# A change to a kernel

A Trainium2 kernel in raw Bass. Each change is traced through the code before it is run; then its result is given, and at the end why.

## The inputs

From the reference program:

~~~python
D_MODEL = 2048
BATCH = 1
SEQ = 256
DEPTH = 1
CHUNK = 64
D_HGRN = D_MODEL // 2
HGRN_HEAD_DIM = 128
HGRN_HEADS = D_HGRN // HGRN_HEAD_DIM
D_POOL = D_MODEL - D_HGRN
POOL_WINDOWS = (2, 4, 8, 16)
N_POOL_GROUPS = len(POOL_WINDOWS)
POOL_GROUP_DIM = D_POOL // N_POOL_GROUPS
D_IN = 4 * D_HGRN + D_POOL
D_FF = 5632
RMS_EPS = 1e-6
kernel_name = "hymba_style_hgrn2_pool_macaron_block"
_drawn_inputs = setup_inputs
def setup_inputs(seed: int = 0) -> dict:
    key = jax.random.key(seed)
    ks = jax.random.split(key, 20)
    n = jax.random.normal
    def gain(k, d):
        return 1.0 + 0.02 * n(k, (DEPTH, d), jnp.float32)
    return {
        "x": n(ks[0], (BATCH, SEQ, D_MODEL), jnp.float32),
        "ffn1_pre_g": gain(ks[1], D_MODEL),
        "ffn1_w_gate": n(ks[2], (DEPTH, D_MODEL, D_FF), jnp.float32) * D_MODEL ** -0.5,
        "ffn1_w_up": n(ks[3], (DEPTH, D_MODEL, D_FF), jnp.float32) * D_MODEL ** -0.5,
        "ffn1_w_down": n(ks[4], (DEPTH, D_FF, D_MODEL), jnp.float32) * D_FF ** -0.5,
        "ffn1_post_g": gain(ks[5], D_MODEL),
        "mix_pre_g": gain(ks[6], D_MODEL),
        "w_in": n(ks[7], (DEPTH, D_MODEL, D_IN), jnp.float32) * D_MODEL ** -0.5,
        "hgrn_lb_logits": n(ks[8], (DEPTH + 1, D_HGRN), jnp.float32),
        "hgrn_g_norm": gain(ks[9], HGRN_HEAD_DIM),
        "w_pool": n(ks[10], (DEPTH, N_POOL_GROUPS, POOL_GROUP_DIM, POOL_GROUP_DIM), jnp.float32) * POOL_GROUP_DIM ** -0.5,
        "pool_scale": gain(ks[11], D_POOL),
        "w_out": n(ks[12], (DEPTH, D_MODEL, D_MODEL), jnp.float32) * D_MODEL ** -0.5,
        "mix_post_g": gain(ks[13], D_MODEL),
        "ffn2_pre_g": gain(ks[14], D_MODEL),
        "ffn2_w_gate": n(ks[15], (DEPTH, D_MODEL, D_FF), jnp.float32) * D_MODEL ** -0.5,
        "ffn2_w_up": n(ks[16], (DEPTH, D_MODEL, D_FF), jnp.float32) * D_MODEL ** -0.5,
        "ffn2_w_down": n(ks[17], (DEPTH, D_FF, D_MODEL), jnp.float32) * D_FF ** -0.5,
        "ffn2_post_g": gain(ks[18], D_MODEL),
    }
def setup_inputs(seed=0):
    import zlib
    import numpy as np
    out = dict(_drawn_inputs(seed))
    spreads = {}
    factors = {'ffn1_pre_g': 3.28,
     'ffn1_post_g': 4.731,
     'hgrn_g_norm': 24.148,
     'pool_scale': 18.369,
     'mix_post_g': 10.977,
     'ffn2_pre_g': 18.521,
     'ffn2_post_g': 35.168}
    for name, (base, spread) in spreads.items():
        noise = np.random.default_rng([zlib.crc32(name.encode()), seed]).standard_normal(out[name].shape)
        drawn = base * np.exp(spread * noise) if base else spread * noise
        out[name] = __import__('jax').numpy.asarray(drawn.astype(out[name].dtype))
    for name, factor in factors.items():
        out[name] = (out[name] * factor).astype(out[name].dtype)
    return out
~~~

## The kernel

This version passes the check below. Parts that the changes do not touch are left out, as marked.

~~~python
import concourse.bass as bass
from concourse import mybir
from concourse.alu_op_type import AluOpType as ALU
from contextlib import ExitStack
P = 128
SEQ, D, FF = 256, 2048, 5632
TOK = SEQ // P
KC = D // P
FC = FF // P
NT = 512
FTILES = FF // NT
DN = D // NT
DH = D // 2
HEADS = DH // P
INTILES = 5 * DH // NT
WINDOWS = (2, 4, 8, 16)
WMAX = max(WINDOWS)
# ... lines 18 to 25 stand in the diff
OUT = IN + 8 * INTILES
U2 = OUT + 2 * KC
D2 = U2 + 16 * FTILES
END = D2 + 2 * FC
G_FFN1, G_MIX, G_FFN2, LB0, LB1, PSC = 0, 16, 32, 48, 56, 64
VROWS = 72
VEARLY = G_MIX
TB = (4, 5, 6)
JUNK = 7
def build(nc, x_d, g1pre_d, w1g_d, w1u_d, w1d_d, g1post_d, mixpre_d, win_d, lb_d, gnorm_d,
# ... lines 36 to 40 left out
    AX = mybir.AxisListType
    K = 1024
    base = (nc.sbuf_base + 63) // 64 * 64
# ... lines 44 to 51 stand in the diff
    xT_lo = at("xT_lo", 168, [P, KC, SEQ], f32r)
    x = at("x", 184, [P, TOK, D])
    nat = at("nat", 200, [P, TOK, NT])
    ident = at("ident", 204, [P, P])
    vrow = at("vrow", 204.5, [P, P])
    vcol = at("vcol", 205, [P, VROWS])
    ss = at("ss", 205.5, [P, 6, TOK, DN])
    ms = at("ms", 205.75, [P, 6, TOK])
    rr = at("rr", 205.875, [P, 6, TOK])
    mhalf = at("mhalf", 206, [P, TOK * HEADS])
    lbt = at("lbt", 206.125, [P, 6, HEADS])
# ... lines 63 to 70 stand in the diff
    T = at("T", 64, [P, HEADS, SEQ])
    pooledT = at("pooledT", 64, [P, HEADS, SEQ])
# ... lines 73 to 80 left out
    S = at("S", 124, [P, HEADS, 3 * P])
# ... lines 82 to 84 left out
    with ExitStack() as ctx:
        ps = [ctx.enter_context(nc.psum_tensor(f"ps{i}", [P, NT], f32)) for i in range(8)]
        def sem(name):
            return ctx.enter_context(nc.semaphore(name))
        raw_in = [sem(f"raw_in{i}") for i in range(RAW)]
        hi_ready, lo_ready = sem("hi_ready"), sem("lo_ready")
        w_used = sem("w_used")
        x_in = [sem(f"x_in{i}") for i in range(DN)]
        vec_in, vrest_in, gain_in, mixw_in = sem("vec_in"), sem("vrest_in"), sem("gain_in"), sem("mixw_in")
        ident_ok, consts_ok = sem("ident_ok"), sem("consts_ok")
        vcol_tr, vcol_ok = sem("vcol_tr"), sem("vcol_ok")
        silu_ok, h_ok = sem("silu_ok"), sem("h_ok")
        h_tr, h_hi, h_lo = sem("h_tr"), sem("h_hi"), sem("h_lo")
        y_done, y_free, y_sq = sem("y_done"), sem("y_free"), sem("y_sq")
# ... lines 99 to 104 stand in the diff
        lev_ready, lev_done, s_last = sem("lev_ready"), sem("lev_done"), sem("s_last")
        o_done, o_sq, hms_ok, hr_ok, orn_ok = (sem(n) for n in ("o_done", "o_sq", "hms_ok", "hr_ok", "orn_ok"))
        pool_mm, pool_ev, wp_mm, yp_hi, yp_lo = (sem(n) for n in ("pool_mm", "pool_ev", "wp_mm", "yp_hi", "yp_lo"))
        yrec_ok, yr_tr, yr_hi, yr_lo = (sem(n) for n in ("yrec_ok", "yr_tr", "yr_hi", "yr_lo"))
        out_ok = sem("out_ok")
# ... lines 110 to 113 left out
        out_kc = list(range(KC // 2, KC)) + list(range(KC // 2))
        def flat(ap):
            return ap.rearrange("p a b -> p (a b)")
        @block.sync
# ... lines 118 to 125 stand in the diff
                for m, w in enumerate((wg, wu)):
                    rows = w[0].rearrange("(c p) f -> p c f", p=P)
# ... lines 128 to 135 left out
            def down(b, w, order):
                rows = w[0].rearrange("(c p) n -> p c n", p=P)
                for i in range(2):
                    for n in range(0, len(order), 2):
                        load(b + len(order) * i + n, rows[:, order[n]:order[n] + 2, 1024 * i:1024 * (i + 1)], 2)
# ... lines 141 to 151 left out
            for t in range(INTILES):
                for q in range(4):
                    load(IN + 8 * t + 2 * q, rows[:, 4 * q:4 * q + 4, in_cols[t]:in_cols[t] + NT], 4)
            down(OUT, wout_d, out_kc)
# ... lines 156 to 165 stand in the diff
            def link(ins):
                count[0] += 1
                ins.then_inc(gp, 1)
                pool.wait_ge(gp, count[0])
            link(nc.gpsimd.memset(ident[:], 0.0))
# ... lines 171 to 193 stand in the diff
                    link(nc.gpsimd.memset(band[:, wi, t:t + 1], 1.0 / (t + 1)))
                for c0, n in ((0, SEQ), (SEQ, P)):
# ... lines 196 to 201 left out
            for li, m in enumerate(LEVELS):
                link(nc.gpsimd.memset(mask[:, li, :], 1.0))
                n = P // (2 * m)
                for blk in range(2):
# ... lines 206 to 210 left out
                    if li < len(LEVELS) - 1 or blk == 0:
                        link(ins)
            ins.then_inc(consts_ok, 1)
# ... lines 214 to 231 stand in the diff
            before = []
            def square(dst, src, signal):
                if before:
                    act.wait_ge(*before[-1])
                squares[signal] += 1
                before.append((signal, squares[signal]))
                nc.scalar.activation(ps[JUNK][:], src, ACT.Square, accum_out=dst).then_inc(signal, 1)
            def x_hi_part(step, g0, s):
                act.wait_ge(x_tr, 8 * step + s + 1)
                for c in range(2):
                    k = 2 * s + c
# ... lines 243 to 297 stand in the diff
            act.wait_ge(vcol_ok, 1)
            x_hi_part(0, G_FFN1, 0)
            x_hi_part(0, G_FFN1, 1)
            for g in range(AHEAD):
# ... lines 302 to 313 stand in the diff
                if 1 <= t <= 4 and h == 4:
                    act.wait_ge(in_tr, t)
                    dst, fn = (T, ACT.Sigmoid) if t <= 2 else (qP, ACT.Copy)
                    h0 = 4 * ((t - 1) % 2)
# ... lines 318 to 331 left out
                if p == 73:
                    act.wait_ge(pool_mm, 1)
                    for c in range(2):
                        nc.scalar.activation(flat(pooledT[:, 2 * c:2 * c + 2, :]), ps[4 + c][:],
                                             ACT.Copy).then_inc(pool_ev, 1)
                if p == 76:
                    act.wait_ge(wp_mm, 1)
                    for c in range(8):
                        ins = nc.scalar.activation(yT_hi[:, 8 + c, :], ps[4 + c // 2][:, SEQ * (c % 2):SEQ * (c % 2 + 1)],
                                                   ACT.Copy, scale=vcol[:, PSC + c:PSC + c + 1])
# ... lines 342 to 353 stand in the diff
                    c0 = 0 if t < 4 else NT * (t % 2)
                    for b in range(TOK):
                        nc.scalar.activation(dst[:, b, c0:c0 + NT], ps[2 * (t % 2) + b][:],
                                             ACT.Silu if t >= 8 else ACT.Copy,
                                             scale=rr[:, 2, b:b + 1]).then_inc(nat_ok, 1)
            for i in range(2):
                for h in range(KC):
                    if i == 0 and h in (0, 4):
                        act.wait_ge(yr_tr, h // 4 + 1)
# ... lines 363 to 375 stand in the diff
            V = nc.vector
            def link(ins):
                count[0] += 1
                ins.then_inc(dv, 1)
                dve.wait_ge(dv, count[0])
            def lo(g, j=0):
                if isinstance(j, int) and g + 16 * j >= END:
                    return
                dve.wait_ge(hi_ready, j * 16 + (g + 1))
                V.tensor_tensor(wlo[:, g % RING, :], raw[:, g // 2 % RAW, 1024 * (g % 2):1024 * (g % 2 + 1)],
                                whi[:, g % RING, :].bitcast(f32), ALU.subtract).then_inc(lo_ready, 1)
            def x_lo_part(step, g0, s):
                dve.wait_ge(x_hi, 8 * step + s + 1)
                for c in range(2):
                    k = 2 * s + c
                    ins = V.scalar_tensor_tensor(out=xT_lo[:, k, :], in0=ps[TB[s % 3]][:, c * SEQ:(c + 1) * SEQ],
# ... lines 392 to 401 stand in the diff
                    V.tensor_tensor(flat(hT_lo[:, bass.ds(j * 4 + 2 * c, 2), :]), ps[4 + c][:],
# ... lines 403 to 418 stand in the diff
                    V.scalar_tensor_tensor(out=nat[:, t, :], in0=ps[2 + t][:], scalar=rr[:, k, t:t + 1],
                                           in1=nat[:, t, :], op0=ALU.mult, op1=ALU.mult).then_inc(h_ok, 1)
            def up(b):
# ... lines 422 to 466 stand in the diff
            x_lo_part(0, G_FFN1, 0)
            x_lo_part(0, G_FFN1, 1)
            for g in range(AHEAD):
                lo(g)
# ... lines 471 to 477 stand in the diff
                m = LEVELS[li]
# ... lines 479 to 485 left out
            def next_level(li):
# ... lines 487 to 491 left out
                ins = V.tensor_tensor(k[:, :, 0, :], k[:, :, 0, :], whole[1], ALU.mult)
                if li < len(LEVELS) - 1:
# ... lines 494 to 500 stand in the diff
                    link(V.tensor_tensor(tmp, vcol[:, LB0:LB0 + 8], vcol[:, LB1:LB1 + 8], ALU.max))
                    V.tensor_tensor(l0, vcol[:, LB0:LB0 + 8], tmp, ALU.subtract)
                    V.tensor_tensor(l1, vcol[:, LB1:LB1 + 8], tmp, ALU.subtract).then_inc(lb_in, 1)
# ... lines 504 to 561 left out
                if p == 77:
                    for c in range(4):
                        dve.wait_ge(yp_hi, c + 1)
                        for q in range(2):
                            n = 2 * c + q
                            ins = V.scalar_tensor_tensor(out=yT_lo[:, 8 + n, :], in0=ps[4 + c][:, SEQ * q:SEQ * (q + 1)],
                                                         scalar=vcol[:, PSC + n:PSC + n + 1],
                                                         in1=yT_hi[:, 8 + n, :].bitcast(f32),
# ... lines 570 to 576 stand in the diff
            for i in range(2):
                for h in range(KC):
                    if i == 0 and h in (0, 4):
                        for c in range(2):
                            dve.wait_ge(yr_hi, h // 2 + c + 1)
# ... lines 582 to 594 stand in the diff
            def three(bank, a_hi, a_lo, s, c0, start, stop):
                mm(bank, a_hi, whi[:, s, c0:c0 + NT], start=start, stop=False)
                mm(bank, a_hi, wlo[:, s, c0:c0 + NT], start=False, stop=False)
                return mm(bank, a_lo, whi[:, s, c0:c0 + NT], start=False, stop=stop)
            def narrow_half(g, j, n, banks, wait=None):
                pe.wait_ge(lo_ready, j * 16 + (g + 1))
                for c in range(2):
                    k = 2 * n + c
                    for t in range(TOK):
# ... lines 604 to 652 stand in the diff
                        for t in range(TOK):
# ... lines 654 to 656 left out
                    if each or c:
                        ins.then_inc(signal, 1)
            def hidden(f, j):
                pe.wait_ge(h_ok, j * 2 + (2 * FTILES * f + 2))
                if not isinstance(j, int) or j:
# ... lines 662 to 708 stand in the diff
                if 1 <= t <= 4 and h == 2:
                    pe.wait_ge(nat_ok, 2 * t)
# ... lines 711 to 768 left out
                if p == 78:
# ... lines 770 to 787 stand in the diff
_OUTS = [((1, SEQ, D), "float32")]
# ... lines 789 to 805 left out
~~~

## The check

Each version is built for the chip and then run in the instruction-level simulator with its race detector on. The run must end, and the outputs must be finite and agree with the reference within bounds. A version can fail by a data race, a semaphore race, a deadlock, NaN or inf, wrong values, a read of memory that it has not written, or a refusal by the build. The simulator fills memory that was never written with NaN and refuses most reads of bytes that still belong to an earlier tile.

## Change 1, to the kernel above

~~~diff
--- before.py
+++ after.py
@@ -18,8 +18,10 @@
 EPS = 1e-6
 LEVELS = (1, 2, 4, 8, 16, 32, 64)
 RAW = 4
-RING = 4
-AHEAD = RING - 1
+RING = 2 * RAW
+AHEAD = 5
+SPLIT = 4
+UNITS = ((0, 0), (0, 1), (1, 0), (1, 1), (0, 2), (1, 2), (0, 3), (1, 3))
 U1 = 0
 D1 = U1 + 16 * FTILES
 IN = D1 + 2 * FC
@@ -44,8 +46,8 @@
     def at(name, kib, shape, dt=f32):
         return nc.alloc_sbuf_tensor_at(name, shape, dt, offset=base + int(kib * K))
     raw = at("raw", 0, [P, RAW, 2048])
+    wlo = at("wlo", 0, [P, RING, 1024], f32r)
     whi = at("whi", 32, [P, RING, 1024], f32r)
-    wlo = at("wlo", 48, [P, RING, 1024], f32r)
     hT_hi = at("hT_hi", 64, [P, FC, SEQ], f32r)
     hT_lo = at("hT_lo", 108, [P, FC, SEQ], f32r)
     xT_hi = at("xT_hi", 152, [P, KC, SEQ], f32r)
@@ -63,8 +65,10 @@
     hss = at("hss", 206.375, [P, TOK, HEADS])
     hms = at("hms", 206.5, [P, TOK, HEADS])
     hrr = at("hrr", 206.625, [P, TOK, HEADS])
-    yg = at("yg", 152, [P, DN, TOK, NT])
-    gpost = at("gpost", 168, [P, D])
+    yg = {(t, n): at(f"yg{t}{n}", kib, [P, NT]) for (t, n), kib in
+          zip(((0, 0), (0, 1), (0, 2), (1, 2), (0, 3), (1, 3), (1, 0), (1, 1)),
+              (152, 154, 160, 162, 164, 166, 200, 202))}
+    gpost = at("gpost", 176, [P, D])
     yT_hi = hT_hi
     yT_lo = hT_lo
     vrest = at("vrest", 64, [P, P])
@@ -99,6 +103,7 @@
         ms_ok, r_ok = sem("ms_ok"), sem("r_ok")
         xn_ok, x_sq = sem("xn_ok"), sem("x_sq")
         x_tr, x_hi, x_lo = sem("x_tr"), sem("x_hi"), sem("x_lo")
+        u_tr, u_hi, u_lo = sem("u_tr"), sem("u_hi"), sem("u_lo")
         dv, gp = sem("dv"), sem("gp")
         nat_ok, in_tr, in_ev, fk_ok = sem("nat_ok"), sem("in_tr"), sem("in_ev"), sem("fk_ok")
         lb_in, lb_exp = sem("lb_in"), sem("lb_exp")
@@ -118,8 +123,8 @@
         def _(sp):
             def load(first_half, src, chunks, j=0):
                 n = first_half // 2
-                if not (isinstance(j, int) and first_half + 16 * j < 2 * RAW):
-                    sp.wait_ge(lo_ready, j * 16 + (first_half - 2 * RAW + 2))
+                if not (isinstance(j, int) and first_half + 16 * j < RING):
+                    sp.wait_ge(w_used, j * 16 + (first_half - RING + 2))
                 dst = raw[:, n % RAW, :].rearrange("p (c f) -> p c f", c=chunks)
                 sp.dma_start(dst, src).then_inc(raw_in[n % RAW], 16)
             def up_tile(b, j, wg, wu):
@@ -156,10 +161,11 @@
             up(U2, w2g_d, w2u_d)
             down(D2, w2d_d, list(range(FC)))
             ov = out_d[0].rearrange("(t p) d -> p t d", p=P)
-            for n in range(DN):
-                sp.wait_ge(xn_ok, TOK * DN * 2 + TOK * (n + 1))
-                sp.dma_start(ov[:, :, n * NT:(n + 1) * NT], x[:, :, n * NT:(n + 1) * NT]).then_inc(out_ok, 16)
-            sp.wait_ge(out_ok, 16 * DN)
+            stores = [(0, 0, 2), (0, 2, 2)] + [(1, n, 1) for n in range(DN)]
+            for t, n, w in stores:
+                sp.wait_ge(xn_ok, TOK * DN * 2 + DN * t + n + w)
+                sp.dma_start(ov[:, t, n * NT:(n + w) * NT], x[:, t, n * NT:(n + w) * NT]).then_inc(out_ok, 16)
+            sp.wait_ge(out_ok, 16 * len(stores))
         @block.gpsimd
         def _(pool):
             count = [0]
@@ -171,23 +177,20 @@
             nc.gpsimd.affine_select(out=ident[:], in_=ident[:], compare_op=ALU.not_equal, fill=1.0, base=0,
                                     pattern=[[-1, P]], channel_multiplier=1).then_inc(ident_ok, 1)
             link(nc.gpsimd.memset(mhalf[:], -0.5))
-            def inv_root(k, half):
-                pool.wait_ge(ms_ok, k + 1)
-                ins = nc.gpsimd.tensor_tensor(rr[:, k, :], ms[:, k, :], mhalf[:, 0:TOK], ALU.pow)
-                if half:
-                    link(ins)
-                    ins = nc.gpsimd.tensor_scalar(rr[:, k, :], rr[:, k, :], 0.5, None, ALU.mult)
-                ins.then_inc(r_ok, 1)
+            def inv_root(n, k, t0=0, t1=TOK):
+                pool.wait_ge(ms_ok, n)
+                nc.gpsimd.tensor_tensor(rr[:, k, t0:t1], ms[:, k, t0:t1], mhalf[:, t0:t1], ALU.pow).then_inc(r_ok, 1)
             def load_gain(b, gain):
                 pool.wait_ge(w_used, b)
                 pool.dma_start(gpost[:], gain[0:1, :].broadcast_to([P, D])).then_inc(gain_in, 16)
-            inv_root(0, False)
+            inv_root(1, 0)
             load_gain(D1, g1post_d)
-            inv_root(1, True)
+            inv_root(2, 1, 0, 1)
+            inv_root(3, 1, 1, 2)
             pool.wait_ge(w_used, IN)
             pool.dma_start(gn_sb[:], gnorm_d[0:1, :].broadcast_to([P, P])).then_inc(mixw_in, 16)
             pool.dma_start(wp_sb[:], wpool_d[0].rearrange("g (c p) d -> p (g c) d", p=P)).then_inc(mixw_in, 16)
-            inv_root(2, False)
+            inv_root(4, 2)
             for wi, w in enumerate(WINDOWS):
                 link(nc.gpsimd.memset(band[:, wi, :], 1.0 / w))
                 for t in range(w - 1):
@@ -214,18 +217,18 @@
             pool.wait_ge(hms_ok, 1)
             nc.gpsimd.tensor_tensor(flat(hrr[:]), flat(hms[:]), mhalf[:], ALU.pow).then_inc(hr_ok, 1)
             load_gain(OUT, mixpost_d)
-            inv_root(3, False)
-            inv_root(4, False)
+            inv_root(5, 3, 0, 1)
+            inv_root(6, 3, 1, 2)
+            inv_root(7, 4)
             load_gain(D2, g2post_d)
-            inv_root(5, True)
+            inv_root(8, 5, 0, 1)
+            inv_root(9, 5, 1, 2)
         @block.scalar
         def _(act):
             def hi(g, j=0):
                 if isinstance(j, int) and g + 16 * j >= END:
                     return
                 act.wait_ge(raw_in[g // 2 % RAW], j * 32 + 16 * (g // 2 // RAW + 1))
-                if not (isinstance(j, int) and g + 16 * j < RING):
-                    act.wait_ge(w_used, j * 16 + (g - RING + 1))
                 nc.scalar.activation(whi[:, g % RING, :], raw[:, g // 2 % RAW, 1024 * (g % 2):1024 * (g % 2 + 1)],
                                      ACT.Copy).then_inc(hi_ready, 1)
             squares = {x_sq: 0, y_sq: 0}
@@ -243,55 +246,106 @@
                     ins = nc.scalar.activation(xT_hi[:, k, :], ps[TB[s % 3]][:, c * SEQ:(c + 1) * SEQ],
                                                ACT.Copy, scale=vcol[:, g0 + k:g0 + k + 1])
                 ins.then_inc(x_hi, 1)
-            def x_square(k, step, n):
+            def x_square(n):
                 for t in range(TOK):
-                    if step:
-                        act.wait_ge(xn_ok, TOK * DN * (step - 1) + TOK * n + t + 1)
-                    square(ss[:, k, t, n:n + 1], x[:, t, n * NT:(n + 1) * NT], x_sq)
+                    square(ss[:, 0, t, n:n + 1], x[:, t, n * NT:(n + 1) * NT], x_sq)
+            def unit_square(k, step, u):
+                t, n = UNITS[u]
+                act.wait_ge(xn_ok, 8 * (step - 1) + u + 1)
+                square(ss[:, k, t, n:n + 1], x[:, t, n * NT:(n + 1) * NT], x_sq)
+            def unit_hi(step, g0, u):
+                t, n = UNITS[u]
+                act.wait_ge(u_tr, 8 * (step - 1) + u + 1)
+                act.wait_ge(xn_ok, 8 * (step - 1) + {0: 2, 4: 6, 6: 8}.get(u, u + 1))
+                for c in range(4):
+                    k = 4 * n + c
+                    ins = nc.scalar.activation(xT_hi[:, k, t * P:(t + 1) * P], ps[TB[u % 3]][:, c * P:(c + 1) * P],
+                                               ACT.Copy, scale=vcol[:, g0 + k:g0 + k + 1])
+                    if c % 2:
+                        ins.then_inc(u_hi, 1)
             def hidden_hi(f, j):
                 for c in range(2):
                     act.wait_ge(h_tr, j * 2 + (2 * FTILES * f + 1 + c))
                     nc.scalar.activation(flat(hT_hi[:, bass.ds(j * 4 + 2 * c, 2), :]), ps[4 + c][:],
                                          ACT.Copy).then_inc(h_hi, 1)
             def up_tile(b, j):
-                f, k, step = (0, 0, 0) if b == U1 else (1, 4, 2)
+                f, k = (0, 0) if b == U1 else (1, 4)
                 first = isinstance(j, int)
-                for h in range(16):
-                    if first and 6 <= h < 6 + DN:
-                        x_square(k, step, h - 6)
+                for h in range(SPLIT if first and f else 0, 16):
+                    if first and not f and 6 <= h < 6 + DN:
+                        x_square(h - 6)
                     if not first and h == 4:
                         hidden_hi(f, j - 1)
                     if h == (13 if first else 8):
                         act.wait_ge(w_used, j * 16 + (b + 8))
                         if first:
-                            act.wait_ge(r_ok, k + 1)
+                            act.wait_ge(r_ok, 7 if f else 1)
                         for t in range(TOK):
                             nc.scalar.activation(nat[:, t, :], ps[t][:], ACT.Silu,
                                                  scale=rr[:, k, t:t + 1]).then_inc(silu_ok, 1)
                     hi(b + h + AHEAD, j)
-                    if first and h < KC // 2 - 2:
-                        x_hi_part(step, G_FFN2 if f else G_FFN1, h + 2)
+                    if first and not f and h < KC // 2 - 2:
+                        x_hi_part(0, G_FFN1, h + 2)
             def up(b):
                 up_tile(b, 0)
                 with act.Fori(1, FTILES) as j:
                     up_tile(b, j)
-                hidden_hi(0 if b == U1 else 1, FTILES - 1)
-            def y_squares(k, d, b, i, n):
-                if n:
-                    act.wait_ge(w_used, b)
-                else:
-                    act.wait_ge(y_done, 2 * d + i + 1)
+            def y_square(k, i, t, n):
+                square(ss[:, k, t, 2 * i + n:2 * i + n + 1], ps[2 * n + t][:], y_sq)
+            def pair_middle(k, d, b):
+                act.wait_ge(y_done, 4 * d + 1)
+                y_square(k, 0, 0, 0)
+                y_square(k, 0, 1, 0)
+                act.wait_ge(w_used, b)
+                y_square(k, 0, 0, 1)
+                y_square(k, 0, 1, 1)
+                hi(b + AHEAD - 1)
+            def pair_last(k, d, b, between):
+                hi(b + 1)
                 for t in range(TOK):
-                    square(ss[:, k, t, 2 * i + n:2 * i + n + 1], ps[2 * n + t][:], y_sq)
-            def pair_end(k, d, b, i):
-                y_squares(k, d, b, i, 0)
-                y_squares(k, d, b, i, 1)
-                hi(b + AHEAD - 1)
+                    for n in range(2):
+                        if t and n:
+                            act.wait_ge(w_used, b)
+                        else:
+                            act.wait_ge(y_done, 4 * d + 2 + 2 * t + n)
+                        y_square(k, 1, t, n)
+                        between(t, n)
+            def boundary(d, k, b, g0):
+                def between(t, n):
+                    if (t, n) == (0, 1):
+                        hi(b + 2)
+                    if (t, n) == (1, 0):
+                        unit_hi(d + 1, g0, 0)
+                        hi(b + 3)
+                pair_last(k, d, b, between)
+                unit_hi(d + 1, g0, 1)
+                unit_hi(d + 1, g0, 2)
+                unit_hi(d + 1, g0, 3)
+                hi(b + 4)
+                unit_hi(d + 1, g0, 4)
+                unit_square(k + 1, d + 1, 0)
+                unit_square(k + 1, d + 1, 1)
+                unit_hi(d + 1, g0, 5)
+                hi(b + 5)
+                unit_square(k + 1, d + 1, 2)
+                unit_square(k + 1, d + 1, 3)
+                unit_hi(d + 1, g0, 6)
+                hi(b + 6)
+                unit_hi(d + 1, g0, 7)
+                unit_square(k + 1, d + 1, 4)
+                unit_square(k + 1, d + 1, 5)
+                hi(b + 7)
+                unit_square(k + 1, d + 1, 6)
+                unit_square(k + 1, d + 1, 7)
+                hi(b + 8)
             def down(b, d, k):
                 for i in range(2):
-                    for h in range(FC - 1):
+                    for h in range(FC - 1 if i == 0 else FC - SPLIT):
+                        if i == 0 and h == 4:
+                            hidden_hi(0 if b == D1 else 1, FTILES - 1)
                         hi(b + FC * i + h + AHEAD)
-                    pair_end(k, d, b + FC * (i + 1), i)
+                    if i == 0:
+                        pair_middle(k, d, b + FC)
             for row, vec in ((G_MIX, mixpre_d), (G_FFN2, g2pre_d), (LB0, lb_d), (PSC, psc_d)):
                 rows = vec.rearrange("a (c p) -> (a c) p", p=P)
                 act.dma_start(vrest[row - VEARLY:row - VEARLY + rows.shape[0], :], rows).then_inc(vrest_in, 16)
@@ -302,12 +356,9 @@
                 hi(g)
             up(U1)
             down(D1, 0, 1)
-            x_hi_part(1, G_MIX, 0)
-            x_hi_part(1, G_MIX, 1)
-            for p in range(8 * INTILES):
+            boundary(0, 1, IN, G_MIX)
+            for p in range(SPLIT, 8 * INTILES):
                 t, h = p // 8, p % 8
-                if 4 <= p < 4 + DN:
-                    x_square(2, 1, p - 4)
                 if p == 10:
                     act.wait_ge(lb_in, 1)
                     nc.scalar.activation(lbt[:, 0:2, :], lbt[:, 0:2, :], ACT.Exp).then_inc(lb_exp, 1)
@@ -342,12 +393,10 @@
                         if c % 2:
                             ins.then_inc(yp_hi, 1)
                 hi(IN + p + AHEAD)
-                if p < KC // 2 - 2:
-                    x_hi_part(1, G_MIX, p + 2)
                 if h == 7:
                     act.wait_ge(w_used, IN + 8 * t + 8)
                     if t == 0:
-                        act.wait_ge(r_ok, 3)
+                        act.wait_ge(r_ok, 4)
                     if 1 <= t <= 3:
                         act.wait_ge(in_tr, t)
                     dst = nat if t < 4 else (v_sb, u_sb, sg)[(t - 4) // 2]
@@ -363,13 +412,14 @@
                         for c in range(2):
                             nc.scalar.activation(flat(yT_hi[:, h + 2 * c:h + 2 * c + 2, :]), ps[4 + h // 2 + c][:],
                                                  ACT.Copy).then_inc(yr_hi, 1)
-                    if h < KC - 1:
+                    if h < (KC - 1 if i == 0 else KC - SPLIT):
                         hi(OUT + KC * i + h + AHEAD)
-                pair_end(3, 1, OUT + KC * (i + 1), i)
-            x_hi_part(2, G_FFN2, 0)
-            x_hi_part(2, G_FFN2, 1)
+                if i == 0:
+                    pair_middle(3, 1, OUT + KC)
+            boundary(1, 3, U2, G_FFN2)
             up(U2)
             down(D2, 2, 5)
+            pair_last(5, 2, END, lambda t, n: None)
         @block.vector
         def _(dve):
             count = [0]
@@ -392,10 +442,23 @@
                                                  scalar=vcol[:, g0 + k:g0 + k + 1], in1=xT_hi[:, k, :].bitcast(f32),
                                                  op0=ALU.mult, op1=ALU.subtract)
                 ins.then_inc(x_lo, 1)
-            def mean_square(k, signal, n):
+            def unit_lo(step, g0, u):
+                t, n = UNITS[u]
+                for c in range(4):
+                    k = 4 * n + c
+                    if c % 2 == 0:
+                        dve.wait_ge(u_hi, 16 * (step - 1) + 2 * u + c // 2 + 1)
+                    ins = V.scalar_tensor_tensor(out=xT_lo[:, k, t * P:(t + 1) * P], in0=ps[TB[u % 3]][:, c * P:(c + 1) * P],
+                                                 scalar=vcol[:, g0 + k:g0 + k + 1],
+                                                 in1=xT_hi[:, k, t * P:(t + 1) * P].bitcast(f32),
+                                                 op0=ALU.mult, op1=ALU.subtract)
+                    if c % 2:
+                        ins.then_inc(u_lo, 1)
+            def mean_square(k, signal, n, t0=0, t1=TOK, over=1.0):
                 dve.wait_ge(signal, n)
-                link(V.tensor_reduce(out=ms[:, k, :], in_=ss[:, k, :, :], op=ALU.add, axis=AX.X))
-                V.tensor_scalar(ms[:, k, :], ms[:, k, :], 1.0 / D, EPS, ALU.mult, ALU.add).then_inc(ms_ok, 1)
+                link(V.tensor_reduce(out=ms[:, k, t0:t1], in_=ss[:, k, t0:t1, :], op=ALU.add, axis=AX.X))
+                V.tensor_scalar(ms[:, k, t0:t1], ms[:, k, t0:t1], over / D, over * EPS,
+                                ALU.mult, ALU.add).then_inc(ms_ok, 1)
             def hidden_lo(f, j):
                 for c in range(2):
                     dve.wait_ge(h_hi, j * 2 + (2 * FTILES * f + 1 + c))
@@ -403,16 +466,16 @@
                                     flat(hT_hi[:, bass.ds(j * 4 + 2 * c, 2), :]).bitcast(f32),
                                     ALU.subtract).then_inc(h_lo, 1)
             def up_tile(b, j):
-                f, k, step = (0, 0, 0) if b == U1 else (1, 4, 2)
+                f, k = (0, 0) if b == U1 else (1, 4)
                 first = isinstance(j, int)
-                for h in range(16):
+                for h in range(SPLIT if first and f else 0, 16):
                     if first and h == 11:
-                        mean_square(k, x_sq, TOK * DN * (step + 1))
+                        mean_square(k, x_sq, 24 if f else 8)
                     if not first and h == 4:
                         hidden_lo(f, j - 1)
                     lo(b + h + AHEAD, j)
-                    if first:
-                        x_after_half(step, 3, G_FFN2 if f else G_FFN1, h)
+                    if first and not f and h < KC // 2 - 2:
+                        x_lo_part(0, G_FFN1, h + 2)
                 dve.wait_ge(w_used, j * 16 + (b + 16))
                 for t in range(TOK):
                     dve.wait_ge(silu_ok, j * 2 + (2 * FTILES * f + t + 1))
@@ -422,45 +485,83 @@
                 up_tile(b, 0)
                 with dve.Fori(1, FTILES) as j:
                     up_tile(b, j)
-                hidden_lo(0 if b == U1 else 1, FTILES - 1)
-            def y_gain(d, i, tiles):
-                for n, t in tiles:
-                    dve.wait_ge(y_sq, 8 * d + 4 * i + 2 * n + t + 1)
-                    c = 2 * i + n
-                    V.tensor_tensor(yg[:, c, t, :], ps[2 * n + t][:], gpost[:, c * NT:(c + 1) * NT],
-                                    ALU.mult).then_inc(y_free, 1)
-            def pair_end(d, k, b, i, g0):
-                y_gain(d, i, ((0, 0), (0, 1), (1, 0)))
-                if i:
-                    mean_square(k, y_sq, 8 * (d + 1))
-                y_gain(d, i, ((1, 1),))
-                if i:
-                    residual(d, k, g0)
+            def y_gain(i, t, n):
+                c = 2 * i + n
+                V.tensor_tensor(yg[t, c][:], ps[2 * n + t][:], gpost[:, c * NT:(c + 1) * NT],
+                                ALU.mult).then_inc(y_free, 1)
+            def pair_middle(d, b):
+                for n in range(2):
+                    for t in range(TOK):
+                        dve.wait_ge(y_sq, 8 * d + 2 * n + t + 1)
+                        y_gain(0, t, n)
                 lo(b + AHEAD - 1)
-            def residual(d, k, g0):
-                dve.wait_ge(r_ok, k + 1)
-                dve.wait_ge(y_free, 12 * (d + 1))
-                for n in range(2 if g0 is not None else DN):
-                    residual_tile(k, n)
-                if g0 is not None:
-                    x_lo_part(d + 1, g0, 0)
-                    x_lo_part(d + 1, g0, 1)
-            def residual_tile(k, n):
+            def last_gain(d, t, n):
+                dve.wait_ge(y_sq, 8 * d + 5 + 2 * t + n)
+                y_gain(1, t, n)
+            def token_root(d, k, t):
+                mean_square(k, y_sq, 8 * d + 6 + 2 * t, t, t + 1, 1.0 if d == 1 else 4.0)
+            def residual(k, t, n):
+                xt = x[:, t, n * NT:(n + 1) * NT]
+                V.scalar_tensor_tensor(out=xt, in0=yg[t, n][:], scalar=rr[:, k, t:t + 1], in1=xt,
+                                       op0=ALU.mult, op1=ALU.add).then_inc(xn_ok, 1)
+            def boundary(d, k, b, g0):
+                def unit(u):
+                    residual(k, *UNITS[u])
+                lo(b + 1)
+                last_gain(d, 0, 0)
+                last_gain(d, 0, 1)
+                token_root(d, k, 0)
+                dve.wait_ge(y_free, 8 * d + 6)
+                dve.wait_ge(r_ok, 3 * d + 2)
+                unit(0)
+                unit(1)
+                last_gain(d, 1, 0)
+                lo(b + 2)
+                unit_lo(d + 1, g0, 0)
+                lo(b + 3)
+                last_gain(d, 1, 1)
+                token_root(d, k, 1)
+                unit_lo(d + 1, g0, 1)
+                dve.wait_ge(y_free, 8 * d + 8)
+                dve.wait_ge(r_ok, 3 * d + 3)
+                unit(2)
+                unit(3)
+                unit_lo(d + 1, g0, 2)
+                unit(4)
+                unit_lo(d + 1, g0, 3)
+                unit(5)
+                lo(b + 4)
+                unit_lo(d + 1, g0, 4)
+                unit(6)
+                unit_lo(d + 1, g0, 5)
+                unit(7)
+                lo(b + 5)
+                unit_lo(d + 1, g0, 6)
+                lo(b + 6)
+                unit_lo(d + 1, g0, 7)
+                lo(b + 7)
+                lo(b + 8)
+            def tail(d, k):
+                last_gain(d, 0, 0)
+                last_gain(d, 0, 1)
                 for t in range(TOK):
-                    xt = x[:, t, n * NT:(n + 1) * NT]
-                    V.scalar_tensor_tensor(out=xt, in0=yg[:, n, t, :], scalar=rr[:, k, t:t + 1], in1=xt,
-                                           op0=ALU.mult, op1=ALU.add).then_inc(xn_ok, 1)
-            def x_after_half(step, k, g0, h):
-                if h < KC // 2 - 2:
-                    x_lo_part(step, g0, h + 2)
-                if step and h in (0, 2):
-                    residual_tile(k, 2 + h // 2)
-            def down(b, d, k, g0):
+                    token_root(d, k, t)
+                    dve.wait_ge(y_free, 8 * d + 6 + 2 * t)
+                    dve.wait_ge(r_ok, 3 * d + 2 + t)
+                    for n in range(DN):
+                        residual(k, t, n)
+                    if t == 0:
+                        last_gain(d, 1, 0)
+                        last_gain(d, 1, 1)
+            def down(b, d):
                 dve.wait_ge(gain_in, 16 * (d + 1))
                 for i in range(2):
-                    for h in range(FC - 1):
+                    for h in range(FC - 1 if i == 0 else FC - SPLIT):
+                        if i == 0 and h == 4:
+                            hidden_lo(0 if b == D1 else 1, FTILES - 1)
                         lo(b + FC * i + h + AHEAD)
-                    pair_end(d, k, b + FC * (i + 1), i, g0)
+                    if i == 0:
+                        pair_middle(d, b + FC)
             dve.wait_ge(vcol_tr, 1)
             V.tensor_copy(vcol[:, 0:VEARLY], ps[0][:, 0:VEARLY]).then_inc(vcol_ok, 1)
             dve.wait_ge(vcol_ok, 1)
@@ -471,7 +572,8 @@
             dve.wait_ge(vcol_tr, 2)
             V.tensor_copy(vcol[:, VEARLY:VROWS], ps[3][:, 0:VROWS - VEARLY]).then_inc(vcol_ok, 1)
             up(U1)
-            down(D1, 0, 1, G_MIX)
+            down(D1, 0)
+            boundary(0, 1, IN, G_MIX)
             def level_pairs(tensor, m):
                 return flat(tensor[:]).rearrange("p (g two m) -> p g two m", two=2, m=m)
             def take_level(li):
@@ -494,7 +596,7 @@
                     link(ins)
                     ins = V.tensor_tensor(f[:, :, 1, m - 1:m], f[:, :, 1, m - 1:m], f[:, :, 0, m - 1:m], ALU.mult)
                 link(ins)
-            for p in range(8 * INTILES):
+            for p in range(SPLIT, 8 * INTILES):
                 t, h = p // 8, p % 8
                 if p == 7:
                     l0, l1, tmp, lb, omlb, rec = (lbt[:, n, :] for n in range(6))
@@ -570,7 +672,6 @@
                                                          op0=ALU.mult, op1=ALU.subtract)
                         ins.then_inc(yp_lo, 1)
                 lo(IN + p + AHEAD)
-                x_after_half(1, 1, G_MIX, p)
             dve.wait_ge(nat_ok, 20)
             for b in range(TOK):
                 V.tensor_tensor(orn[:, b, NT:DH], orn[:, b, NT:DH], sg[:, b, NT:DH], ALU.mult).then_inc(yrec_ok, 1)
@@ -582,13 +683,15 @@
                             V.tensor_tensor(flat(yT_lo[:, h + 2 * c:h + 2 * c + 2, :]), ps[4 + h // 2 + c][:],
                                             flat(yT_hi[:, h + 2 * c:h + 2 * c + 2, :]).bitcast(f32),
                                             ALU.subtract).then_inc(yr_lo, 1)
-                    if h < KC - 1:
+                    if h < (KC - 1 if i == 0 else KC - SPLIT):
                         lo(OUT + KC * i + h + AHEAD)
                 if i == 0:
                     dve.wait_ge(gain_in, 32)
-                pair_end(1, 3, OUT + KC * (i + 1), i, G_FFN2)
+                    pair_middle(1, OUT + KC)
+            boundary(1, 3, U2, G_FFN2)
             up(U2)
-            down(D2, 2, 5, None)
+            down(D2, 2)
+            tail(2, 5)
         @block.tensor
         def _(pe):
             mm = nc.tensor.matmul
@@ -604,49 +707,103 @@
                         ins = three(banks[t][:], xT_hi[:, k, t * P:(t + 1) * P], xT_lo[:, k, t * P:(t + 1) * P],
                                     g % RING, c * NT, k == 0, k == KC - 1)
                 ins.then_inc(w_used, 1)
-            def wide_tile(g, n, first, last, k, a_hi, a_lo, i=0, free=None):
-                for t in range(TOK):
-                    if free is not None:
-                        pe.wait_ge(y_free, i * 4 + (free + 2 * n + t + 1))
-                    ins = three(ps[2 * n + t][:], a_hi[:, k, t * P:(t + 1) * P], a_lo[:, k, t * P:(t + 1) * P],
-                                g % RING, n * NT, first, last)
-                return ins
-            def wide_pair(b, order, a_hi, a_lo, free, before, i=0, per=0):
+            def wide(g, n, t, k, a_hi, a_lo, start=False, stop=False):
+                return three(ps[2 * n + t][:], a_hi[:, k, t * P:(t + 1) * P], a_lo[:, k, t * P:(t + 1) * P],
+                             g % RING, n * NT, start, stop)
+            def wide_start(b, order, a_hi, a_lo, ready):
+                for n in range(2):
+                    ready(n)
+                    for h in range(2):
+                        if n == 0:
+                            pe.wait_ge(lo_ready, b + h + 1)
+                        for t in range(TOK):
+                            ins = wide(b + h, n, t, order[h], a_hi, a_lo, start=h == 0)
+                        if n:
+                            ins.then_inc(w_used, 1)
+            def wide_halves(b, order, a_hi, a_lo, before, h0, h1):
+                for h in range(h0, h1):
+                    before(h)
+                    pe.wait_ge(lo_ready, b + h + 1)
+                    for n in range(2):
+                        for t in range(TOK):
+                            ins = wide(b + h, n, t, order[h], a_hi, a_lo)
+                    ins.then_inc(w_used, 1)
+            def wide_end(b, order, a_hi, a_lo):
                 last = len(order) - 1
-                for h, k in enumerate(order[:-2]):
-                    before(h)
-                    pe.wait_ge(lo_ready, i * per + (b + h + 1))
-                    for n in range(2):
-                        ins = wide_tile(b + h, n, h == 0, False, k, a_hi, a_lo, i, free if h == 0 else None)
-                    ins.then_inc(w_used, 1)
-                pe.wait_ge(lo_ready, i * per + (b + last + 1))
+                pe.wait_ge(lo_ready, b + last + 1)
                 for n in range(2):
                     for h in (last - 1, last):
-                        ins = wide_tile(b + h, n, False, h == last, order[h], a_hi, a_lo)
-                        if n and h < last:
+                        for t in range(TOK):
+                            ins = wide(b + h, n, t, order[h], a_hi, a_lo, stop=h == last)
+                        if n:
                             ins.then_inc(w_used, 1)
                     if n == 0:
                         ins.then_inc(y_done, 1)
-                ins.then_inc(w_used, 1)
-            def transpose_x(step, s):
-                if step:
-                    pe.wait_ge(xn_ok, 8 * (step - 1) + 2 * (s // 2) + 2)
-                elif s % 2 == 0:
+            def wide_split(b, order, a_hi, a_lo, between=None):
+                last = len(order) - 1
+                for t in range(TOK):
+                    for n in range(2):
+                        for h in range(last - SPLIT + 1, last + 1):
+                            if between and t and n and h == last - SPLIT // 2 + 1:
+                                between()
+                            if not t and not n:
+                                pe.wait_ge(lo_ready, b + h + 1)
+                            ins = wide(b + h, n, t, order[h], a_hi, a_lo, stop=h == last)
+                            if t and n:
+                                ins.then_inc(w_used, 1)
+                        if not (t and n):
+                            ins.then_inc(y_done, 1)
+            def transpose_unit(step, u):
+                t, n = UNITS[u]
+                pe.wait_ge(xn_ok, 8 * (step - 1) + u + 1)
+                if 8 * (step - 1) + u >= 3:
+                    pe.wait_ge(u_lo, 16 * (step - 1) + 2 * (u - 2))
+                for c in range(4):
+                    k = 4 * n + c
+                    ins = nc.tensor.transpose(ps[TB[u % 3]][:, c * P:(c + 1) * P], x[:, t, k * P:(k + 1) * P], ident[:])
+                ins.then_inc(u_tr, 1)
+            def first_halves(b, d):
+                step = d + 1
+                transpose_unit(step, 1)
+                for t in range(TOK):
+                    pe.wait_ge(y_free, 8 * d + 5 + 2 * t)
+                    for h in range(SPLIT):
+                        if (t, h) in ((1, 0), (1, 1), (1, 2)):
+                            transpose_unit(step, h + 3)
+                        pe.wait_ge(u_lo, 16 * (step - 1) + 4 * t + h + 1)
+                        if t == 0:
+                            pe.wait_ge(lo_ready, b + h + 1)
+                        for c in range(2):
+                            k = 2 * h + c
+                            if (t, h, c) == (0, 2, 1):
+                                transpose_unit(step, 2)
+                            ins = three(ps[t][:], xT_hi[:, k, t * P:(t + 1) * P], xT_lo[:, k, t * P:(t + 1) * P],
+                                        (b + h) % RING, c * NT, k == 0, False)
+                        if t:
+                            ins.then_inc(w_used, 1)
+            def rest_of_units(step, h):
+                if h == SPLIT:
+                    transpose_unit(step, 6)
+                if h == SPLIT + 1:
+                    transpose_unit(step, 7)
+                pe.wait_ge(u_lo, 16 * (step - 1) + 4 * (h // 2) + 3 + h % 2)
+            def transpose_x(s):
+                if s % 2 == 0:
                     pe.wait_ge(x_in[s // 2], 16)
-                if 8 * step + s >= 3:
-                    pe.wait_ge(x_lo, 8 * step + s - 2)
+                if s >= 3:
+                    pe.wait_ge(x_lo, s - 2)
                 for c in range(2):
                     k = 2 * s + c
                     for t in range(TOK):
                         ins = nc.tensor.transpose(ps[TB[s % 3]][:, c * SEQ + t * P:c * SEQ + (t + 1) * P],
                                                   x[:, t, k * P:(k + 1) * P], ident[:])
                 ins.then_inc(x_tr, 1)
-            def x_before_half(step, h):
+            def x_before_half(h):
                 if h == 0:
-                    transpose_x(step, 0)
+                    transpose_x(0)
                 if h + 1 < KC // 2:
-                    transpose_x(step, h + 1)
-                pe.wait_ge(x_lo, 8 * step + h + 1)
+                    transpose_x(h + 1)
+                pe.wait_ge(x_lo, h + 1)
             def transpose_tile(src, c0, banks, signal, each):
                 for c in range(2):
                     for q in range(2):
@@ -662,47 +819,64 @@
                     pe.wait_ge(h_lo, j * 2 + 2 * FTILES * f)
                 transpose_tile(nat, 0, (4, 5), h_tr, True)
             def up_tile(b, j):
-                f, step = (0, 0) if b == U1 else (1, 2)
+                f = 0 if b == U1 else 1
                 first = isinstance(j, int)
-                for h in range(16):
+                for h in range(SPLIT if first and f else 0, 16):
                     if not first and h == 3:
                         hidden(f, j - 1)
                     if first and h < 8:
-                        x_before_half(step, h)
+                        if f:
+                            rest_of_units(2, h)
+                        else:
+                            x_before_half(h)
                     if first and not f and h == 1:
                         n = VROWS - VEARLY
                         pe.wait_ge(vrest_in, 64)
                         nc.tensor.transpose(ps[3][:, 0:n], vrest[0:n, :], ident[0:n, 0:n]).then_inc(vcol_tr, 1)
                     if first and not f and h == 8:
                         pe.wait_ge(vcol_ok, 2)
-                    if h == 0 and (f or not first):
+                    if h == 0 and not first:
                         pe.wait_ge(silu_ok, j * 2 + 2 * FTILES * f)
-                    if h == 8 and (f or not first):
+                    if h == 8 and not first:
                         pe.wait_ge(h_ok, j * 2 + 2 * FTILES * f)
+                    if h == 8 and first and f:
+                        pe.wait_ge(y_free, 16)
                     narrow_half(b + h, j, h % 8, ps[0:2] if h < 8 else ps[2:4])
             def up(b):
                 up_tile(b, 0)
                 with pe.Fori(1, FTILES) as j:
                     up_tile(b, j)
-                hidden(0 if b == U1 else 1, FTILES - 1)
-            def down(b, d):
-                pe.sem_inc(y_free, 4)
+            def second_pair(d, b):
+                return lambda n: pe.wait_ge(y_free, 8 * d + 2 + 2 * n)
+            def down(b, d, last):
                 f = 0 if b == D1 else 1
+                order = list(range(FC))
                 pe.wait_ge(h_lo, 2 * FTILES * (f + 1) - 2)
+                def ready(n):
+                    pe.wait_ge((silu_ok, h_ok)[n], 2 * FTILES * (f + 1))
                 def before(h):
+                    if h == 3:
+                        hidden(f, FTILES - 1)
                     if h == FC - 4:
                         pe.wait_ge(h_lo, 2 * FTILES * (f + 1))
-                with pe.Fori(0, 2) as i:
-                    wide_pair(b, list(range(FC)), hT_hi, hT_lo, 12 * d, before, i, FC)
+                wide_start(b, order, hT_hi, hT_lo, ready)
+                wide_halves(b, order, hT_hi, hT_lo, before, 2, FC - 2)
+                wide_end(b, order, hT_hi, hT_lo)
+                wide_start(b + FC, order, hT_hi, hT_lo, second_pair(d, b))
+                wide_halves(b + FC, order, hT_hi, hT_lo, lambda h: None, 2, FC - SPLIT)
+                wide_split(b + FC, order, hT_hi, hT_lo, last)
             pe.wait_ge(ident_ok, 1)
             pe.wait_ge(vec_in, 16)
             nc.tensor.transpose(ps[0][:, 0:VEARLY], vrow[0:VEARLY, :], ident[0:VEARLY, 0:VEARLY]).then_inc(vcol_tr, 1)
             up(U1)
-            down(D1, 0)
-            for p in range(8 * INTILES):
+            down(D1, 0, lambda: transpose_unit(1, 0))
+            first_halves(IN, 0)
+            for p in range(SPLIT, 8 * INTILES):
                 t, h = p // 8, p % 8
                 if t == 0:
-                    x_before_half(1, h)
+                    rest_of_units(1, h)
+                if p == 8:
+                    pe.wait_ge(y_free, 8)
                 if h == 0 and t >= 2:
                     pe.wait_ge(nat_ok, 2 * (t - 1))
                 narrow_half(IN + p, 0, h, ps[2 * (t % 2):2 * (t % 2) + 2])
@@ -770,18 +944,23 @@
                     pe.wait_ge(yrec_ok, 2)
                     pe.wait_ge(yp_lo, 4)
                     transpose_tile(orn, 0, (4, 5), yr_tr, False)
-            pe.wait_ge(nat_ok, 20)
-            pe.sem_inc(y_free, 4)
+            def ready_first(n):
+                pe.wait_ge(nat_ok, 18 + 2 * n)
             def before_first(h):
                 if h == 3:
                     pe.wait_ge(yrec_ok, 4)
                     transpose_tile(orn, NT, (6, 7), yr_tr, False)
                 if h in (8, 12):
                     pe.wait_ge(yr_lo, 2 * (h // 4 - 1))
-            wide_pair(OUT, out_kc, yT_hi, yT_lo, 12, before_first)
-            wide_pair(OUT + KC, out_kc, yT_hi, yT_lo, 16, lambda h: None)
+            wide_start(OUT, out_kc, yT_hi, yT_lo, ready_first)
+            wide_halves(OUT, out_kc, yT_hi, yT_lo, before_first, 2, KC - 2)
+            wide_end(OUT, out_kc, yT_hi, yT_lo)
+            wide_start(OUT + KC, out_kc, yT_hi, yT_lo, second_pair(1, OUT))
+            wide_halves(OUT + KC, out_kc, yT_hi, yT_lo, lambda h: None, 2, KC - SPLIT)
+            wide_split(OUT + KC, out_kc, yT_hi, yT_lo, lambda: transpose_unit(2, 0))
+            first_halves(U2, 1)
             up(U2)
-            down(D2, 2)
+            down(D2, 2, None)
 _INS = ["x", "ffn1_pre_g", "ffn1_w_gate", "ffn1_w_up", "ffn1_w_down", "ffn1_post_g", "mix_pre_g", "w_in",
         "hgrn_lb_logits", "hgrn_g_norm", "w_pool", "pool_scale", "w_out", "mix_post_g", "ffn2_pre_g",
         "ffn2_w_gate", "ffn2_w_up", "ffn2_w_down", "ffn2_post_g"]
~~~

### Trace

1. The diff in order.
 - Constants: `RING = 2 * RAW` (8), `AHEAD = 5`, `SPLIT = 4`, table `UNITS`.
 - `wlo` moves to offset 0, over `raw`; `whi` grows to 32 KiB.
 - `yg` becomes eight 2 KiB pieces at 152 to 156, 160 to 168 and 200 to 204; `gpost` moves to 176.
 - New semaphores `u_tr`, `u_hi`, `u_lo`.
 - SP: `load` waits on `w_used`; output stores go by token tile.
 - Pool: `inv_root` by token range, the 0.5 multiply gone.
 - ACT: `hi` loses its `w_used` wait; new `pair_middle`, `pair_last`, `boundary`, `unit_hi`, `unit_square`.
 - DVE: `boundary`, `unit_lo`, `token_root`, `tail`.
 - PE: `wide_start`, `wide_halves`, `wide_end`, `wide_split`, `first_halves`, `transpose_unit`; the `sem_inc(y_free, 4)` lines go.

2. Weight ring. Half g of `raw` lies at (g//2%4)·8 KiB + (g%2)·4 KiB = (g%8)·4 KiB, and `wlo[:, g % RING]` at the same bytes. `lo` is therefore an exact in-place subtract, after `dve.wait_ge(hi_ready, ...)`, so ACT has read the slot. Does the next DMA overwrite a `wlo` still in use? The load of g, g+1 waits `w_used` ≥ g-6, so halves through g-7 are consumed: exactly the old occupants g-8 and g-7. `whi` inherits this through `raw_in`. Symbolic j adds 16 halves, two whole rings. It closes.

3. Coverage of `hi`/`lo`. D1 first pass: h 0..42 gives b+5..b+47, and `pair_middle` gives b+48. Second pass: h 0..39 gives b+49..b+88, which is IN. `boundary` gives IN+1..IN+8, and p=4 gives IN+9. At p=79 it is OUT+4; OUT passes give OUT+5..19, 20, 21..32=U2; the boundary gives U2+1..8 and `up_tile` starts at h=4 with U2+9. D2's last is END, which returns at the guard. No half is missed or doubled.

4. Wide pass. `wide_start` waits `silu_ok` for banks 0,1 and `h_ok` for 2,3. `hidden(f, FTILES - 1)` runs at h=3, ACT and DVE take it at h=4, and h=40 waits all of `h_lo`; chunks 40..43 are the last tile. The second pass waits `y_free` 8d+2 and 8d+4, matching the n-then-t gain order. `y_done` is 1 from `wide_end` and 3 from `wide_split`; ACT waits 4d+1, then 4d+2, +3, +4, and `w_used` for the last. Counts agree.

5. Can `wide_split` deadlock, holding back four `w_used`? It needs only `lo(b-1)`, already queued through b; loads of b+2 and b+3 need `w_used` ≥ b-4, already met. Its inner `transpose_unit(step, 0)` needs `xn_ok` 8d+1. DVE reaches `unit(0)` after gains (0,0),(0,1), with `y_sq` 8d+6, and Pool's r_ok 3d+2; none needs the end of the split. It closes.

6. Boundary, d=0. PE transposes unit 1 (`xn_ok` 2), then needs `u_lo` 1..4 and lo(b)..lo(b+3). DVE issues `unit_lo` 0, `lo(b+3)`, gain (1,1) (after `w_used` ≥ b), `unit_lo` 1. Unit 2's transpose needs `xn_ok` 3, issued after `unit_lo` 1. Units 3,4,5 come at t=1, h=0,1,2 with `xn_ok` 4,5,6; DVE's `unit(5)` follows `unit_lo` 3, fed by unit 3's transpose, issued earlier. Units 6 and 7 go at h=4,5. ACT's `hi(b+8)` needs `w_used` b+2, given during t=1. PE waits 11, 12, 15, 16 in `rest_of_units`, the pairs of units 5 and 7. No cycle. Bank reuse waits 2(u-2), all of unit u-3.

7. Do `yg` and `xT_hi` collide? `unit_hi` u0 writes k 0..3 (152..156), over yg(0,0),(0,1), after `xn_ok` 2. u4 writes 160..164, over yg(0,2),(1,2), after 6; u6 writes 164..168 after 8. yg(1,0),(1,1) sit in `nat`, whose last transpose precedes `y_done`. The next `nat` write on ACT follows its waits on units 2 and 3. The map `{0: 2, 4: 6, 6: 8}` closes this.

8. `gpost` covers `xT_lo` k 8..15. `unit_lo` 4 is the first to write there, after both last gains and `dve.wait_ge(y_free, 8 * d + 8)`. Its DMA waits on `w_used` at D1, OUT or D2, past the last `xT_lo` read by PE. It closes.

9. Roots. `ms_ok` and `r_ok` run 1..9; consumers wait 1, 2, 3, 4, 5, 6, 7, 8, 9. Scaling mean and EPS by 4.0 gives half the root for d=0 and d=2, replacing the removed multiply. `x_sq` reaches 8, 16, 24. The mixer's own `mean_square(2, ...)` call is left out; its defaults keep the old form.

10. PSUM readers. `unit_hi` signals `u_hi` after c=1, while ACT goes on to c=2,3 of bank `TB[u % 3]`; DVE may then read c=0,1 of the same bank. Is this a conflict? Both only read, so no value depends on order, and PE's next write waits on `u_lo`. The Trainium skill, on the PSUM page, states that ScalarE and VectorE reads of one bank and quadrant together do collide on the chip. The printed `x_hi_part` signalled only after the whole bank. So this is a real hazard on hardware; whether the simulator's detector counts two reads is not shown. It stays open as the main risk.

11. Other banks. First halves write ps[0] after y_free 8d+5 and ps[1] after 8d+7, the gains on those banks; ps[2] and ps[3] wait 8 or 16. Squares write ps[7] in a chain, and OUT's use of ps[7] is finished by `yr_lo` 4 at h=12.

12. Stores wait 18, 20, then 21..24, matching the tail's t-then-n order; `out_ok` is awaited in total, 96.

13. Weighing. Ring, aliasing, counts and order all close. The riskiest new access is `unit_lo` reading half a bank while ACT reads the other half: no bytes are written there, and `pe.wait_ge(u_lo, ...)` guards the rewrite. If the detector flags read against read, the outcome is B; otherwise a pass is expected.

Verdict before the run: it passes the check (chance of passing: 62 in 100).

### Result

The version failed with a data race.

~~~text
PsumBankConflict: PSUM bank conflict (core 0): DVE READ(ps4) and the earlier Activation READ(ps4) both use PSUM bank 4, partitions 0-31, and nothing orders them: the earlier instruction is Activation instruction #350 and engine DVE is only synchronized with Activation instructions through #348.
Prior Instruction I-1131 : ACT Activation out=[dt.float32r@xT_hi_54_set+768:[[4096, 128], [1, 128]]] in=[dt.float32@ps4_set+384:[[512, 128], [1, 128]], 0, dt.float32@vcol_60_set+19:[[72, 128], [1, 1]], 0] func=ActivationFunctionType.Copy  update:S[u_hi]++1
Current Instruction I-2305 : DVE TensorScalarPtr wait:S[u_hi]>=1 out=[dt.float32r@xT_lo_55_set:[[4096, 128], [1, 128]]] in=[dt.float32@ps4_set:[[512, 128], [1, 128]], dt.float32@vcol_60_set+16:[[72, 128], [1, 1]], dt.float32@xT_hi_54_set:[[4096, 128], [1, 128]]] op0=AluOpType.mult reverse0=False op1=AluOpType.subtract reverse1=False apply_transpose=False is_tensor_scalar_addr=False is_scalar_tensor_tensor=True is_tensor_tensor_scan=False negate_second_output=False 
~~~

## Trying a fix

Step 10 found this. DVE I-2305, released by `u_hi` >= 1, reads `ps4` for c=0; Activation I-1131, writing `xT_hi` +768 from `ps4` +384, is c=3 of that unit. DVE is synchronized only through #348, not #350. Its first read must await the unit's second `u_hi`.

~~~diff
--- before.py
+++ after.py
@@ -447,6 +447,6 @@
                 for c in range(4):
                     k = 4 * n + c
-                    if c % 2 == 0:
-                        dve.wait_ge(u_hi, 16 * (step - 1) + 2 * u + c // 2 + 1)
+                    if c == 0:
+                        dve.wait_ge(u_hi, 16 * (step - 1) + 2 * u + 2)
                     ins = V.scalar_tensor_tensor(out=xT_lo[:, k, t * P:(t + 1) * P], in0=ps[TB[u % 3]][:, c * P:(c + 1) * P],
                                                  scalar=vcol[:, g0 + k:g0 + k + 1],
~~~

The count 2u+2 comes after c=3, so all four Activation reads of the bank precede the first DVE read, for every unit and both boundaries. `unit_hi` waits on nothing between its four copies, so no cycle is added, and every semaphore total stays. PE still waits for all of unit u-3 through `u_lo`. What remains is a second fault hidden behind the first, in the new boundary order or in a left-out mixer line. Chance of passing: 83 in 100.

The patched version passed the check.

The run confirms that waiting for `16 * (step - 1) + 2 * u + 2` before the first DVE read satisfies the check, and that the forecast's possible second fault did not appear. The patched version was not run on a chip. The patch cures the fault. It gives up the overlap of DVE's blocks 0 and 1 with ACT's blocks 2 and 3 of one unit. ACT's increment after block 1 now releases no wait of its own; no other printed place needs mending.

## Why change 1 failed

The rule that decides the case is in the message and on the Trainium skill's PSUM page: two engines on one bank and quadrant collide, reads against reads included, even at disjoint columns. Before the change, `x_hi_part` signalled `x_hi` once, after its last copy out of the bank, and `x_lo_part` waited for that count. On a chip, reads that coincided would do harm: the page measured status 1004 and mostly wrong data for the colliding readers.

The trace in hindsight. Step 10 found the exact pair, cited the collision rule and noted that `x_hi_part` signals only after the whole bank. It also said "no value depends on order" and left open how the detector treats two reads; step 13 then leaned to a pass. The first statement is false by the very page it cites: colliding readers mostly get wrong data. The check names a race detector, and bank, quadrant and the early increment were all there to be read.

Step 13's reason, "no bytes are written there", tests for a write where the rule goes by bank and quadrant and counts reads too. Its other guard, `pe.wait_ge(u_lo, ...)`, orders only PE's rewrite and says nothing about ACT against DVE.

To carry over. When a change splits one completion signal into several for parts of a single PSUM bank, check that the engine released early cannot touch that bank, in a 32-partition quadrant that the signalling engine still reads or writes, before that engine has finished there. Other columns of the bank do not keep the two apart, and two reads collide as well.
